# A change to a kernel

A Trainium2 kernel in Tile. Each change is traced through the code before it is run; then its result is given, and at the end why.

## The inputs

From the reference program:

~~~python
D_MODEL = 1024
BATCH = 1
SEQ = 1024
DEPTH = 1
DEC_BATCH = 1
DEC_SEQ = 512
PAST_LEN = 128
A_HEADS = 8
A_HEAD_DIM = 128
A_WIDTH = A_HEADS * A_HEAD_DIM
B_WIDTH = D_MODEL
CONV_WIDTH = 3
CHUNK = 64
EPS = 1e-6
F_MIN = 1e-20
SPLIT_WIDTHS = (A_WIDTH, A_WIDTH, A_WIDTH, A_WIDTH, A_WIDTH, B_WIDTH, B_WIDTH, B_WIDTH, B_WIDTH, D_MODEL, D_MODEL)
PROJ_WIDTH = sum(SPLIT_WIDTHS)
SPLIT_POINTS = tuple(sum(SPLIT_WIDTHS[:j + 1]) for j in range(len(SPLIT_WIDTHS) - 1))
kernel_name = "hgrn2_shortconv_gated_hybrid_encoder"
_drawn_inputs = setup_inputs
def setup_inputs(seed: int = 0) -> dict:
    key = jax.random.key(seed)
    ks = jax.random.split(key, 14)
    f32 = jnp.float32
    nrm = jax.random.normal
    return {
        "x_prompt": nrm(ks[0], (BATCH, SEQ, D_MODEL), f32),
        "x_sample": nrm(ks[1], (DEC_BATCH, DEC_SEQ, D_MODEL), f32),
        "norm_g": 1.0 + 0.05 * nrm(ks[2], (DEPTH, D_MODEL), f32),
        "w_in": nrm(ks[3], (DEPTH, D_MODEL, PROJ_WIDTH), f32) * (D_MODEL ** -0.5),
        "lb_fwd": 1.0 + 0.1 * nrm(ks[4], (DEPTH, A_WIDTH), f32),
        "lb_bwd": 1.0 + 0.1 * nrm(ks[5], (DEPTH, A_WIDTH), f32),
        "hnorm_g": 1.0 + 0.05 * nrm(ks[6], (DEPTH, A_WIDTH), f32),
        "conv_w": nrm(ks[7], (DEPTH, CONV_WIDTH, B_WIDTH), f32) * (CONV_WIDTH ** -0.5),
        "conv_b": 0.02 * nrm(ks[8], (DEPTH, B_WIDTH), f32),
        "w_a": nrm(ks[9], (DEPTH, A_WIDTH, D_MODEL), f32) * (A_WIDTH ** -0.5),
        "w_b": nrm(ks[10], (DEPTH, B_WIDTH, D_MODEL), f32) * (B_WIDTH ** -0.5),
        "w_o": nrm(ks[11], (DEPTH, D_MODEL, D_MODEL), f32) * (D_MODEL ** -0.5),
        "final_g": 1.0 + 0.05 * nrm(ks[12], (D_MODEL,), f32),
    }
def setup_inputs(seed=0):
    import zlib
    import numpy as np
    out = dict(_drawn_inputs(seed))
    spreads = {}
    factors = {'hnorm_g': 3.718, 'conv_b': 8.0}
    for name, (base, spread) in spreads.items():
        noise = np.random.default_rng([zlib.crc32(name.encode()), seed]).standard_normal(out[name].shape)
        drawn = base * np.exp(spread * noise) if base else spread * noise
        out[name] = __import__('jax').numpy.asarray(drawn.astype(out[name].dtype))
    for name, factor in factors.items():
        out[name] = (out[name] * factor).astype(out[name].dtype)
    return out
~~~

## The kernel

This version passes the check below. Parts that the changes do not touch are left out, as marked.

~~~python
from contextlib import ExitStack
from functools import partial
import numpy as np
import concourse.bass as bass
import concourse.tile as tile
from concourse import mybir
from concourse._compat import with_exitstack
F32 = mybir.dt.float32
F32R = mybir.dt.float32r
U8 = mybir.dt.uint8
AF = mybir.ActivationFunctionType
ALU = mybir.AluOpType
PSUM = bass.MemoryType.PSUM
DRAM = bass.MemoryType.DRAM
P = 128
D = 1024
NH = 8
KT = 8
TB = 512
CPB = TB // P
Q32 = 32
EPS = 1e-6
F_MIN = 1e-20
SMALL = (1, 2, 4, 8, 16)
LEVELS = SMALL + (32, 64)
SPLIT = {n: i * NH for i, n in enumerate(("q", "ff", "fb", "i", "za", "cB", "cC", "cx", "zb", "ga", "gb"))}
WARM = 14
PASSES = ((0, 0), (0, 1), (1, 0))
def ap(t, start, dims):
    full = t[:]
    return bass.AP(full.tensor, full.offset + start, [list(full.ap[0]), *[list(d) for d in dims]])
@with_exitstack
def trunk_kernel(ctx: ExitStack, tc: tile.TileContext, xs, w, outs, masks_d, ident_d):
    nc = tc.nc
    V, A, G, T = nc.vector, nc.scalar, nc.gpsimd, nc.tensor
    load = store = nc.sync.dma_start
    const = ctx.enter_context(tc.tile_pool(name="const", bufs=1))
    dram = ctx.enter_context(tc.tile_pool(name="dram", bufs=1, space=DRAM))
    x_p, x_s = xs
    x_tiles = [x_p[i * P:(i + 1) * P, :] for i in range(8)] + [x_s[i * P:(i + 1) * P, :] for i in range(4)]
    o_tiles = [outs[0][i * P:(i + 1) * P, :] for i in range(8)] + [outs[1][i * P:(i + 1) * P, :] for i in range(4)]
    ident = const.tile([P, P], F32, name="ident")
    neghalf = const.tile([P, CPB], F32, name="neghalf")
    V.memset(neghalf, -0.5)
    def split(hi, lo, src):
        A.activation(hi, src, AF.Copy)
        V.tensor_tensor(lo, src, hi.bitcast(F32), op=ALU.subtract)
    def mm_tokens(out, lhs, parts):
        for k in range(KT):
            for n, (a, b) in enumerate(PASSES):
                T.matmul(out, lhs(k, a), parts[k // 2][b][:, k % 2, :],
                         start=k == 0 and n == 0, stop=k == KT - 1 and n == 2)
    def mm_channels(out, whl, rhs):
        for k in range(KT):
            for n, (a, b) in enumerate(PASSES):
                T.matmul(out, whl[a][:, k, :], rhs(k, b), start=k == 0 and n == 0, stop=k == KT - 1 and n == 2)
    def rsqrt(pool, t, name):
        r = pool.tile(list(t.shape), F32, name=f"rs_{name}")
        G.tensor_tensor(r, t, neghalf[:, :t.shape[-1]], op=ALU.pow)
        return r
    def x_tile(pool, i):
        y = pool.tile([P, D], F32, name="x_sb", bufs=5)
        load(y, x_tiles[i])
        return y
    def normed(pool, i, gain, ahead=()):
        y = ahead.pop(0) if ahead else x_tile(pool, i)
        ss = pool.tile([P, 1], F32, name="ss")
        A.activation(pool.tile([P, D], F32, name="junk", bufs=1), y, AF.Square, scale=D ** -0.5, accum_out=ss)
        V.tensor_scalar_add(ss, ss, EPS)
        r = rsqrt(pool, ss, "x")
        for c in range(0, D, 512):
            V.scalar_tensor_tensor(y[:, c:c + 512], y[:, c:c + 512], r, gain[:, c:c + 512], op0=ALU.mult, op1=ALU.mult)
        return y
    keep = ctx.enter_context(tc.tile_pool(name="keep", bufs=1, reuse_waits="tile"))
    def slot(pool, i):
        return [pool.tile([P, 4, TB], F32R, name=f"s{i}_{x}") for x in "hl"]
    hs_d = dram.tile([P, KT, TB], F32, name="hs_d")
    v_d = dram.tile([12, P, D], F32, name="v_d")
    zg_d = dram.tile([NH, P, 2 * TB], F32, name="zg_d")
    ws_d = dram.tile([len(SPLIT) * NH, 2, P, KT, P], F32, name="ws_d")
    wv_d = dram.tile([2, P, KT, D], F32, name="wv_d")
    fkq_d = [dram.tile([NH, P, 5, TB], F32, name=f"fkq_d{t}") for t in range(2)]
    def by_block(name):
        p, q = dram.tile([KT, P, 2 * TB], F32, name=f"{name}_p"), dram.tile([KT, P, TB], F32, name=f"{name}_s")
        return [p, q], [p[:, :, 0:TB], p[:, :, TB:2 * TB], q]
    (cz_x, cz_d), (oz_x, oz_d), (pb_x, _), (m_x, _), (ga_x, ga_d), (gb_x, gb_d) = (
        by_block(n) for n in ("cz", "oz", "pb", "m", "sga", "sgb"))
    sg_d = {"ga": ga_d, "gb": gb_d}
    def gate_value(out, z, h):
        A.activation(out, z, AF.Sigmoid)
        V.scalar_tensor_tensor(out, z, hgc[:, h:h + 1], out, op0=ALU.mult, op1=ALU.mult)
    def forget(f, k, raw, d, h):
        A.activation(f, raw, AF.Sigmoid)
        A.activation(k, raw, AF.Sigmoid, scale=-1.0)
        V.tensor_scalar(f, f, omls[d][:, h:h + 1], lbs[d][:, h:h + 1], op0=ALU.mult, op1=ALU.add)
        V.tensor_scalar_max(f, f, F_MIN)
        V.tensor_scalar_mul(k, k, omls[d][:, h:h + 1])
    def conv(out, u, j):
        n = out.shape[-1]
        V.tensor_scalar(out, u[:, 1:1 + n], cw[:, 1, j:j + 1], cb[:, j:j + 1], op0=ALU.mult, op1=ALU.add)
        V.scalar_tensor_tensor(out, u[:, 0:n], cw[:, 0, j:j + 1], out, op0=ALU.mult, op1=ALU.add)
        V.scalar_tensor_tensor(out, u[:, 2:2 + n], cw[:, 2, j:j + 1], out, op0=ALU.mult, op1=ALU.add)
    outer, right, left, order_pe = (ExitStack() for _ in range(4))
    with ExitStack() as st:
        pool = lambda name, **k: st.enter_context(tc.tile_pool(name=name, **k))
        hp = pool("htp", bufs=1, reuse_waits="tile")
        B = {n: slot(keep if i < 2 else hp, i) for i, n in enumerate(("B11", "T2", "T3", "T1", "B21", "T4", "B22"))}
        vst, p0st = ExitStack(), ExitStack()
        wv, pv = (vst.enter_context(tc.tile_pool(name=n, bufs=1)) for n in ("wv", "pv"))
        psv = vst.enter_context(tc.tile_pool(name="psv", bufs=1, space=PSUM))
        p0 = p0st.enter_context(tc.tile_pool(name="p0", bufs=2, side="right"))
        B["B12"] = [pv.tile([P, 4, TB], F32R, name=f"B12_{s}") for s in "hl"]
        def transposed(y, half):
            tp = psv.tile([P, 4, P], F32, name="tp", bufs=4)
            for k in range(4):
                T.transpose(tp[:, k, :], y[:, (4 * half + k) * P:(4 * half + k + 1) * P], ident)
            return tp
        def pure(c):
            for t in range(2):
                y = normed(p0, t * CPB + c, gain, x_ahead)
                for half in range(2):
                    n, cols = f"B{half + 1}{t + 1}", slice(c * P, (c + 1) * P)
                    tp = transposed(y, half)
                    split(*(z[:, :, cols] for z in B[n]), tp)
        def mixed(k):
            t = wp.tile([P, 4, TB], F32, name="w2_raw", bufs=2)
            q = {n: t[:, i, :] for i, n in enumerate(("B11", "B12", "B21", "B22"))}
            for n in q:
                V.tensor_tensor(q[n], B[n][0][:, k, :].bitcast(F32), B[n][1][:, k, :].bitcast(F32), op=ALU.add)
            for n, x, y in (("B11", "B12", "B11"), ("B12", "B22", "B12"), ("B22", "B22", "B11"), ("B21", "B21", "B22")):
                V.tensor_tensor(q[n], q[x], q[y], op=ALU.subtract)
            for n, x in (("T2", "B22"), ("T3", "B12"), ("T1", "B11"), ("T4", "B21")):
                split(*(z[:, k, :] for z in B[n]), q[x])
        def value_weights(col):
            parts = []
            for k in range(0, KT, 2):
                hl = [wv.tile([P, 2, 256], F32R, name=f"v_{s}", bufs=7) for s in "hl"]
                raw = wv.tile([P, 2, 256], F32, name="v_raw", bufs=2)
                c0 = SPLIT["i"] * P + col
                load(raw, w["w_in"][k * P:(k + 2) * P, c0:c0 + 256].rearrange("(k p) c -> p k c", p=P))
                split(*hl, raw)
                parts += [[z[:, i, :] for z in hl] for i in range(2)]
            return parts
        def prompt_values(col, parts, c):
            for t in range(2):
                pp = psv.tile([P, 256], F32, name="pp", bufs=4)
                for k in range(KT):
                    for m, (a, b) in enumerate(PASSES):
                        T.matmul(pp, B[f"B{k // 4 + 1}{t + 1}"][a][:, k % 4, c * P:(c + 1) * P], parts[k][b],
                                 start=k == 0 and m == 0, stop=k == KT - 1 and m == 2)
                s = pv.tile([P, 256], F32, name="st", bufs=2)
                A.copy(s, pp)
                store(v_d[t * CPB + c, :, col:col + 256], s)
        gain = p0.tile([P, D], F32, name="gain", bufs=1)
        x_ahead = [x_tile(p0, 0)]
        load(ident, ident_d)
        load(gain, w["norm_g"].to_broadcast([P, D]))
        idle = p0.tile([P, P], F32, name="idle", bufs=1)
        V.memset(idle, 0.0)
        for n in range(WARM):
            T.matmul(psv.tile([P, 4, P], F32, name="tp", bufs=4)[:, 0, :], idle, idle, start=True, stop=True)
        pure(0)
        parts = value_weights(0)
        pure(1)
        prompt_values(0, parts, 0)
        for c in range(2, CPB):
            pure(c)
            prompt_values(0, parts, c - 1)
        prompt_values(0, parts, CPB - 1)
        parts = value_weights(256)
        for c in range(CPB):
            y = normed(p0, 8 + c, gain)
            for half in range(2):
                t = p0.tile([P, 4, P], F32, name="hs")
                A.copy(t, transposed(y, half))
                store(hs_d[:, 4 * half:4 * half + 4, c * P:(c + 1) * P], t)
            prompt_values(256, parts, c)
        lbs, omls = [], []
        for name, src in (("lbb", "lb_bwd"), ("lbf", "lb_fwd")):
            raw = const.tile([P, NH], F32, name=f"raw_{name}")
            load(raw, w[src].rearrange("o (h p) -> p (o h)", p=P))
            e = const.tile([P, NH], F32, name=f"e_{name}")
            V.tensor_tensor(e, raw, raw, op=ALU.subtract)
            A.activation(e, e, AF.Exp)
            r = const.tile([P, NH], F32, name=f"r_{name}")
            V.reciprocal(r, e)
            V.tensor_tensor(r, e, r, op=ALU.mult)
            lb = const.tile([P, NH], F32, name=name)
            V.tensor_tensor(lb, r, r, op=ALU.subtract)
            oml = const.tile([P, NH], F32, name=f"om_{name}")
            V.tensor_scalar(oml, lb, -1.0, 1.0, op0=ALU.mult, op1=ALU.add)
            lbs.append(lb)
            omls.append(oml)
        hgc = const.tile([P, NH], F32, name="hgc")
        load(hgc, w["hnorm_g"].rearrange("o (h p) -> p (o h)", p=P))
        cw = const.tile([P, 3, NH], F32, name="cw")
        load(cw, w["conv_w"].rearrange("o t (j p) -> p (o t) j", p=P))
        cb = const.tile([P, NH], F32, name="cb")
        load(cb, w["conv_b"].rearrange("o (j p) -> p (o j)", p=P))
        mk_f = const.tile([P, len(SMALL) * Q32], F32, name="mk_f")
        load(mk_f, masks_d)
        mk = const.tile([P, len(SMALL), Q32], U8, name="mk")
        V.tensor_copy(mk, mk_f.rearrange("p (l c) -> p l c", c=Q32))
        parts = value_weights(512)
        p0st.close()
        rp = outer.enter_context(tc.tile_pool(name="rp", bufs=1, side="right", reuse_waits="tile"))
        cs = right.enter_context(tc.tile_pool(name="cs", bufs=1, side="right", reuse_waits="tile"))
        wp = st.enter_context(tc.tile_pool(name="wpp", bufs=1, side="right", reuse_waits="tile"))
        for col in (512, 768):
            if col > 512:
                parts = value_weights(col)
            for c in range(CPB):
                prompt_values(col, parts, c)
                if c % 2 == 0:
                    mixed((col - 512) // 128 + c // 2)
        vst.close()
        cp, ps = pool("cp", bufs=1, reuse_waits="tile"), pool("psp", bufs=1, space=PSUM, reuse_waits="tile")
        def w2_parts(src):
            hl = [wp.tile([P, 4, P], F32R, name=f"w2_{s}", bufs=5) for s in "hl"]
            split(*hl, src)
            return hl
        def project2(n1, n2, j):
            raw = wp.tile([P, 4, TB], F32, name="w2_raw", bufs=2).rearrange("p (m a) (k c) -> p m (a k) c", m=2, c=P)
            for m, n in enumerate((n1, n2)):
                col = (SPLIT[n] + j) * P
                load(raw[:, m, :, :], w["w_in"][:, col:col + P].rearrange("(k p) c -> p k c", p=P))
            a11, a12, a21, a22 = (raw[:, m, 4 * k:4 * k + 4, :] for m in range(2) for k in range(2))
            S = cp.tile([P, 4, 4, P], F32, name="w2_S", bufs=1)
            s1, s2, s3, s4 = (S[:, i, :, :] for i in range(4))
# ... lines 230 to 232 left out
            V.tensor_tensor(s4, a12, s2, op=ALU.subtract)
            def parts(src, kept=None):
                hl = w2_parts(src)
                if kept:
                    for a, z in enumerate(hl):
                        store(ws_d[SPLIT[(n1, n2)[kept[0]]] + j, a, :, 4 * kept[1]:4 * kept[1] + 4, :], z.bitcast(F32))
                return hl
            def prod(src, b, kept=None):
                hl = parts(src, kept)
                bank = ps.tile([P, TB], F32, name="pp", bufs=8)
                for k in range(4):
                    for i, (x, y) in enumerate(PASSES):
                        T.matmul(bank, hl[x][:, k, :], B[b][y][:, k, :], start=k == 0 and i == 0, stop=k == 3 and i == 2)
                return bank
            def plus(out, src, b, t, kept=None):
                p = prod(src, b, kept)
                V.tensor_tensor(out, p, t, op=ALU.add)
                return p
            c11, c12, c21, c22 = (cp.tile([P, TB], F32, name="tmp", bufs=8) for _ in range(4))
            A.copy(c11, prod(a11, "B11", (0, 0)))
            plus(c12, s2, "T2", c11)
            plus(c21, s3, "T3", c12)
            p5 = plus(c22, s1, "T1", c21)
            V.tensor_tensor(c12, p5, c12, op=ALU.add)
            plus(c11, a12, "B21", c11, (0, 1))
            parts(a21, (1, 0))
            plus(c21, a22, "T4", c21, (1, 1))
            plus(c12, s4, "B22", c12)
            return (c11, c21), (c12, c22)
        for j in range(NH):
            for t, (q, z) in enumerate(project2("q", "za", j)):
                s = cp.tile([P, TB], F32, name="sg", bufs=4)
                A.copy(s, q)
                store(fkq_d[t][j, :, 4, :], s)
                s = cp.tile([P, TB], F32, name="sg", bufs=4)
                gate_value(s, z, j)
                store(zg_d[j, :, t * TB:(t + 1) * TB], s)
            for t, pr in enumerate(project2("ff", "fb", j)):
                for d, z in zip((1, 0), pr):
                    f = cp.tile([P, TB], F32, name="sg", bufs=4)
                    k = cp.tile([P, TB], F32, name="sk", bufs=2)
                    forget(f, k, z, d, j)
                    store(fkq_d[t][j, :, d, :], f)
                    store(fkq_d[t][j, :, 2 + d, :], k)
            cu = cp.tile([P, 2 * TB + 2], F32, name="cu")
            V.memset(ap(cu, 0, [[2 * TB + 1, 2], [1, 1]]), 0.0)
            for t, (x, c) in enumerate(project2("cx", "cC", j)):
                V.tensor_tensor(cu[:, 1 + t * TB:1 + (t + 1) * TB], x, c, op=ALU.mult)
            cv = cp.tile([P, 2 * TB], F32, name="cv")
            conv(cv, cu, j)
            for t, (b, z) in enumerate(project2("cB", "zb", j)):
                o = cv[:, t * TB:(t + 1) * TB]
                V.tensor_tensor(o, b, o, op=ALU.mult)
                s = cp.tile([P, TB], F32, name="sg", bufs=4)
                A.activation(s, z, AF.Sigmoid)
                V.tensor_tensor(s, z, s, op=ALU.mult)
                V.tensor_tensor(o, o, s, op=ALU.mult)
                store(cz_d[t][j], o)
            for half in range(2):
                cols = slice(half * TB, (half + 1) * TB)
                raw = cp.tile([P, TB], F32, name="v_raw")
                load(raw, w["w_in"][j * P:(j + 1) * P, SPLIT["i"] * P + half * TB:SPLIT["i"] * P + (half + 1) * TB])
                for a, z in enumerate(w2_parts(raw.rearrange("p (k c) -> p k c", c=P))):
                    store(wv_d[a, :, j, cols], z.rearrange("p k c -> p (k c)").bitcast(F32))
            if j == NH - 1:
                ahead = [rp.tile([P, 1024], F32, name="w_raw", bufs=2) for _ in range(2)]
                for a, z in enumerate(ahead):
                    load(z.rearrange("p (k c) -> p k c", c=P), ws_d[SPLIT["q"], a])
            for t, pr in enumerate(project2("ga", "gb", j)):
                for g, z in zip(("ga", "gb"), pr):
                    s = cp.tile([P, TB], F32, name="sg", bufs=4)
                    A.activation(s, z, AF.Sigmoid)
                    store(sg_d[g][t][j], s)
    opened = lambda stack, name, **k: stack.enter_context(tc.tile_pool(name=name, reuse_waits="tile", **k))
    with outer:
# ... lines 308 to 311 left out
        ps = opened(left, "psg", bufs=1, space=PSUM)
        order_pe.enter_context(tc.manual_schedule(engines={T.engine}))
        def gtile(name, shape, bufs=1):
            return gp.tile([P, *shape], F32, name=name, bufs=bufs)
        def bank(name, bufs, shape=(CPB, P)):
            return ps.tile([P, *shape], F32, name=name, bufs=bufs)
        class Group:
            def __init__(self, h, blocks):
                self.h, self.tbs, self.n = h, blocks, len(blocks) * CPB
                self.done = []
        class Block:
            def __init__(self, group, b):
                self.g, self.b, self.tb = group, b, group.tbs[b]
                self.F, self.K, self.q = gtile("F", [2, TB], 3), gtile("K", [2, TB], 3), gtile("q", [TB], 3)
        def loaded(group, b):
            k = Block(group, b)
            src = fkq_d[k.tb][group.h]
            load(k.F, src[:, 0:2, :])
            load(k.K, src[:, 2:4, :])
            load(k.q, src[:, 4, :])
            return k
        def decays(k):
            F, K, q = k.F, k.K, k.q
            k.Q = Q = gtile("Q", [2, TB], 3)
            V.scalar_tensor_tensor(Q, ap(q, 0, [[0, 2], [1, TB]]), float(P) ** -0.5, F, op0=ALU.mult, op1=ALU.mult)
            k.kd = gtile("kd", [TB], 2)
            V.tensor_tensor(k.kd, K[:, 0, :], K[:, 1, :], op=ALU.add)
            Ts = [(F, TB)]
            while Ts[-1][1] > CPB:
                t, m = Ts[-1]
                tn = gtile(f"T{TB * 2 // m}", [2, m // 2], 1 if m // 2 > CPB else 4)
                G.tensor_tensor(tn, ap(t, 0, [[m, 2], [2, m // 2]]), ap(t, 1, [[m, 2], [2, m // 2]]), op=ALU.mult)
                Ts.append((tn, m // 2))
            k.total = Ts[-1][0]
            k.cats = []
            for hs, (t, m) in zip(LEVELS, Ts):
                nb = TB // (2 * hs)
                cat = gtile("cat", [2, TB], 8)
                k.cats.append(cat)
                kall = ap(K, TB, [[2 * hs, nb], [hs - TB, 2], [1, hs]])
                qall = ap(Q, 0, [[2 * hs, nb], [hs + TB, 2], [1, hs]])
                A.copy(ap(cat, 0, [[2 * hs, nb], [hs, 2], [1, hs]]), kall)
                A.copy(ap(cat, TB, [[2 * hs, nb], [hs, 2], [1, hs]]), qall)
                V.tensor_tensor(kall, kall, ap(t, m + 1, [[2, nb], [-m - 1, 2], [0, hs]]), op=ALU.mult)
                V.tensor_tensor(qall, qall, ap(t, 1, [[2, nb], [m - 1, 2], [0, hs]]), op=ALU.mult)
        def score_products(k, levels):
            pairs = [(k.kd, k.q)] + [(c[:, 0, :], c[:, 1, :]) for c in k.cats[:6]]
            for li in levels:
                if li % 4 == 0:
                    k.sc.append(bank("sc", 2, (4, CPB, Q32)))
                kk, qq = pairs[li]
                for c in range(CPB):
                    for s in range(4):
                        o = c * P + s * Q32
                        t = c * P + (s ^ 1) * Q32 if li == 6 else o
                        T.matmul(k.sc[-1][s * Q32:(s + 1) * Q32, li % 4, c, :], kk[:, o:o + Q32], qq[:, t:t + Q32],
                                 start=True, stop=True)
        def near_scores(k):
            k.sc = []
            score_products(k, range(4))
            k.near = near = gtile("near", [CPB, Q32])
            A.activation(near, k.sc[0][:, 0, :, :], AF.Copy, scale=float(P) ** -0.5)
            for li in range(1, 4):
                pick(k, li)
        def pick(k, li):
            V.copy_predicated(k.near, mk[:, li - 1, :].unsqueeze(1).to_broadcast([P, CPB, Q32]),
                              k.sc[li // 4][:, li % 4, :, :])
        def scores(k):
            score_products(k, range(4, 7))
            for li in range(4, 6):
                pick(k, li)
            k.pt = pt = gtile("pt", [CPB, P], 3)
            for s in range(4):
                r, x = slice(s * Q32, (s + 1) * Q32), slice((s ^ 1) * Q32, ((s ^ 1) + 1) * Q32)
                A.copy(pt[r, :, x], k.sc[1][r, 2, :, :])
                A.copy(pt[r, :, r], k.near[r, :, :])
            far_scores(k)
        def far_scores(k):
            sc = bank("sc", 2, (CPB, 64))
            kk, qq = k.cats[6][:, 0, :], k.cats[6][:, 1, :]
            for c in range(CPB):
                for s in range(2):
                    o, t = c * P + s * 64, c * P + (1 - s) * 64
                    T.matmul(sc[s * 64:(s + 1) * 64, c, :], kk[:, o:o + 64], qq[:, t:t + 64], start=True, stop=True)
            for s in range(2):
                A.copy(k.pt[s * 64:(s + 1) * 64, :, (1 - s) * 64:(2 - s) * 64], sc[s * 64:(s + 1) * 64, :, :])
        def chunks_for(k, d):
            cs = [c for c in range(CPB) if (k.b * CPB + c < k.g.n - 1 if d else k.b * CPB + c > 0)]
            return cs, slice(cs[0], cs[-1] + 1)
        def transpose_keys(k):
            k.kT = []
            for d in (1, 0):
                cs, span = chunks_for(k, d)
                p = bank("u", 3)
                for c in cs:
                    T.transpose(p[:, c, :], k.K[:, d, c * P:(c + 1) * P], ident)
                kT = gtile("kT", [CPB, P], 2)
                A.copy(kT[:, span, :], p[:, span, :])
                k.kT.append(kT)
        def contributions(k):
            g = k.g
            if k.b == 0:
                g.us = gtile(f"us{g.n}", [2, g.n, P])
            for d, kT in zip((1, 0), k.kT):
                cs, span = chunks_for(k, d)
                p = bank("u", 3)
                for c in cs:
                    T.matmul(p[:, c, :], kT[:, c, :], g.v[:, k.b * CPB + c, :], start=True, stop=True)
                A.copy(g.us[:, d, k.b * CPB + span.start:k.b * CPB + span.stop, :], p[:, span, :])
            g.done.append(k)
        def states(g):
            us = g.us
            for d, cs in ((1, range(1, g.n - 1)), (0, range(g.n - 2, 0, -1))):
                for c in cs:
                    t = g.done[c // CPB].total[:, d, c % CPB:c % CPB + 1]
                    V.scalar_tensor_tensor(us[:, d, c, :], us[:, d, c + (1 - 2 * d), :], t, us[:, d, c, :],
                                           op0=ALU.mult, op1=ALU.add)
        def outputs(g, b):
            for k in g.done[b:b + 1]:
                p = bank("o", 1)
                for c in range(CPB):
                    n = k.b * CPB + c
                    cols = slice(c * P, (c + 1) * P)
                    mms = [(k.pt[:, c, :], g.v[:, n, :])]
                    if n > 0:
                        mms.append((k.Q[:, 1, cols], g.us[:, 1, n - 1, :]))
                    if n < g.n - 1:
                        mms.append((k.Q[:, 0, cols], g.us[:, 0, n + 1, :]))
                    for m, (l, r) in enumerate(mms):
                        T.matmul(p[:, c, :], l, r, start=m == 0, stop=m == len(mms) - 1)
                k.oz = oz = gtile("oz", [CPB, P], 3)
                ss = gtile("sso", [CPB], 2)
                for c in range(CPB):
                    A.activation(oz[:, c, :], p[:, c, :], AF.Square, accum_out=ss[:, c:c + 1])
                V.tensor_scalar(ss, ss, 1.0 / P, EPS, op0=ALU.mult, op1=ALU.add)
                r = rsqrt(gp, ss, "o")
                for c in range(CPB):
                    A.activation(oz[:, c, :], p[:, c, :], AF.Copy, scale=r[:, c:c + 1])
        def finish(g, b):
            for k in g.done[b:b + 1]:
                p = bank("u", 3)
                for c in range(CPB):
                    T.transpose(p[:, c, :], k.oz[:, c, :], ident)
                V.tensor_tensor(k.oz, p, g.zg[:, k.b * TB:(k.b + 1) * TB].rearrange("p (c t) -> p c t", c=CPB), op=ALU.mult)
                store(oz_d[k.tb][g.h], k.oz.rearrange("p c t -> p (c t)"))
        hT = [slot(keep, i) for i in range(2)]
        with tc.high_priority():
            for k in range(KT // 2):
                hl = [z[:, 2 * (k % 2):2 * (k % 2) + 2, :] for z in hT[k // 2]]
                raw = hl[1].bitcast(F32)
                load(raw, hs_d[:, 2 * k:2 * k + 2, :])
                split(*hl, raw)
        gate_tile = lambda: cs.tile([P, TB], F32, name="sg", bufs=2)
        sample = {}
        def parts_from(src, shape):
            hl = [wp.tile([P, 1024], F32R, name=f"w_{s}", bufs=5).rearrange("p (a b) -> p a b", a=shape[0]) for s in "hl"]
            for a, z in enumerate(hl):
                load(z.bitcast(F32), src[a])
            return hl
        def wide(half):
            def prepare():
                return [parts_from(wv_d[:, :, k:k + 2, half * 512:half * 512 + 512], (2, 512)) for k in range(0, KT, 2)]
            def multiply(parts):
                for c in range(CPB):
                    pp = ps_p.tile([P, TB], F32, name="pp", bufs=2)
                    mm_tokens(pp, lambda k, a: hT[k // 4][a][:, k % 4, c * P:(c + 1) * P], parts)
                    s = cp.tile([P, TB], F32, name="sg", bufs=2)
                    A.copy(s, pp)
                    store(v_d[8 + c, :, half * 512:(half + 1) * 512], s)
            return prepare, multiply
        def narrow(name, h):
            def prepare():
                if (name, h) == ("q", 0):
                    return [z.rearrange("p (k c) -> p k c", c=P).bitcast(F32R) for z in ahead]
                return parts_from(ws_d[SPLIT[name] + h], (KT, P))
            def multiply(whl):
                pp = ps_p.tile([P, TB], F32, name="pp", bufs=2)
                mm_channels(pp, whl, lambda k, b: hT[k // 4][b][:, k % 4, :])
                use(name, h, pp)
            return prepare, multiply
        def use(name, h, pp):
            if name == "q":
                g = Group(h, (2,))
                sample[h] = Block(g, 0)
                A.copy(sample[h].q, pp)
            elif name in ("ff", "fb"):
                d, k = int(name == "ff"), sample[h]
                forget(k.F[:, d, :], k.K[:, d, :], pp, d, h)
            elif name == "za":
                g = sample[h].g
                g.zg = gtile("zg", [TB], 2)
                gate_value(g.zg, pp, h)
            elif name == "cx":
                sample["cu"] = cu = cp.tile([P, TB + 2], F32, name="cu")
                V.memset(ap(cu, 0, [[TB + 1, 2], [1, 1]]), 0.0)
                A.copy(cu[:, 1:1 + TB], pp)
            elif name == "cC":
                cu = sample["cu"]
                V.tensor_tensor(cu[:, 1:1 + TB], pp, cu[:, 1:1 + TB], op=ALU.mult)
                sample["cv"] = cv = cp.tile([P, TB + 2], F32, name="cv")[:, 0:TB]
                conv(cv, cu, h)
            elif name == "cB":
                V.tensor_tensor(sample["cv"], pp, sample["cv"], op=ALU.mult)
            else:
                s = gate_tile()
                A.activation(s, pp, AF.Sigmoid)
                if name == "zb":
                    cv = sample["cv"]
                    V.tensor_tensor(s, pp, s, op=ALU.mult)
                    V.tensor_tensor(cv, cv, s, op=ALU.mult)
                    store(cz_d[2][h], cv)
# ... lines 523 to 530 left out
        AHEAD = 3
        def prepare(n):
            while todo and len(ready) < n:
                p, m = todo.pop(0)
                ready.append((m, p()))
        def unit():
            prepare(AHEAD + 1)
            if ready:
                m, x = ready.pop(0)
                m(x)
        def prompt_group(h):
            return Group(h, (0, 1))
        def values(g):
            g.v = gtile(f"v{g.n}", [g.n, P])
            src = v_d[0:8] if g.n == 8 else v_d[8:12]
            load(g.v, src[:, :, g.h * P:(g.h + 1) * P].rearrange("c p e -> p c e"))
        order = []
# ... lines 548 to 599 left out
        gate_tile = lambda: io.tile([P, TB], F32, name="io")
        def operands(O, names, rows):
            def step(k):
                r = [(None, None)] * 2
                for half in range(2):
                    if half == 1 or any(n not in ("B21", "B22") for n in names):
                        t = io.tile([P, 2, TB], F32, name="io")
                        load(t.rearrange("p a b -> p (a b)"), rows(4 * half + k))
                        r[half] = t[:, 0, :], t[:, 1, :]
                (b11, b12), (b21, b22) = r
                def part(n, src):
                    if n in names:
                        split(*(z[:, k, :] for z in O[n]), src)
                def minus(out, x, y, *users):
                    if any(n in names for n in users):
                        V.tensor_tensor(out, x, y, op=ALU.subtract)
                part("B11", b11)
                part("B21", b21)
                part("B22", b22)
                minus(b11, b12, b11, "T1", "T2", "T4")
                part("T1", b11)
                minus(b12, b22, b12, "T3")
                part("T3", b12)
                minus(b22, b22, b11, "T2", "T4")
                part("T2", b22)
                minus(b21, b21, b22, "T4")
                part("T4", b21)
            return [partial(step, k) for k in range(4)]
        def act_parts(src, *slots):
            res = []
            for k in range(KT):
                hl = [z[:, k % 4, :] for z in slots[k // 4]]
                raw = hl[1].bitcast(F32)
                load(raw, src[k])
                split(*hl, raw)
                res.append(hl)
            return res
        def raw_block(src):
            raw = rp.tile([P, 1024], F32, name="w_raw", bufs=2)
            load(raw.rearrange("p (k c) -> p k c", c=P), src)
            return raw
        def wide_parts(src):
            hl = [wp.tile([P, 1024], F32R, name=f"w_{x}", bufs=5) for x in "hl"]
            split(*(z[:, 0:src.shape[-1]] for z in hl), src)
            return hl
        def block_weights(mat, j):
            hl = wide_parts(raw_block(mat[:, j * P:(j + 1) * P].rearrange("(k p) c -> p k c", p=P)))
            return [z.rearrange("p (k c) -> p k c", c=P) for z in hl]
        halves = lambda t: (t[:, 0:TB], t[:, TB:2 * TB])
        class Rows:
            def __init__(self, srcs):
                self.raws = [raw_block(x) for x in srcs]
                self.S = None
            def sums(self, second):
                if self.S is None:
                    self.S = wk.tile([P, 2, 1024], F32, name="S")
# ... lines 656 to 665 left out
            def first(self):
                self.f = wide_parts(self.raws[0])
        def prepared(srcs):
            r = Rows(srcs(0))
            r.first()
            r.sums(0)
            r.sums(1)
            return r
        def products(O, last, r, srcs, use):
            i = 0
            while r.raws:
                r = two_blocks(O, r, partial(use, i), None if i else last, partial(srcs, i + 1))
                i += 1
        def two_blocks(O, r, use, last, later):
            def prod(hl, half, n):
                bank = ps.tile([P, TB], F32, name="pw", bufs=5)
                for k in range(4):
                    for i, (x, y) in enumerate(PASSES):
                        c = half * TB + k * P
                        T.matmul(bank, hl[x][:, c:c + P], O[n][y][:, k, :], start=k == 0 and i == 0, stop=k == 3 and i == 2)
                return bank
            def plus(out, p, t):
                V.tensor_tensor(out, p, t, op=ALU.add)
            c11, c12, c21 = (wk.tile([P, TB], F32, name="c", bufs=6) for _ in range(3))
# ... lines 690 to 710 left out
        def plain(whl, act):
            pp = ps.tile([P, TB], F32, name="pw", bufs=5)
            mm_channels(pp, whl, lambda k, b: act[k][b])
            return pp
        def weights_ahead(name, steps):
            whl = [block_weights(w[name], j) for j in range(3)]
            yield None
            for j in range(NH):
                if j + 3 < NH:
                    whl.append(block_weights(w[name], j + 3))
                yield j, whl.pop(0)
                if j % 2 == 0 and steps:
                    steps.pop(0)()
        def branch_b_sample(blocks, act):
            for j, whl in blocks:
                s = io.tile([P, TB], F32, name="io")
                load(s, gb_x[1][j])
                V.tensor_tensor(s, plain(whl, act), s, op=ALU.mult)
                store(pb_x[1][j], s)
        def branch_prompt(name, O, last, finish_block, pb=None):
            s = {}
            def srcs(i):
                js = range(2 * i, min(2 * i + 2, NH))
                for j in js:
                    yield w[name][:, j * P:(j + 1) * P].rearrange("(k p) c -> p k c", p=P)
                for j in js:
                    s[j] = io.tile([P, 2, TB], F32, name="io")
                    load(s[j].rearrange("p a b -> p (a b)"), (gb_x if name == "w_b" else ga_x)[0][j])
                    if name == "w_a":
                        pb[j] = io.tile([P, 2, TB], F32, name="io")
                        load(pb[j].rearrange("p a b -> p (a b)"), pb_x[0][j])
            def use(i, m, t, c, more):
                m += 2 * i
                u = wk.tile([P, TB], F32, name="sum", bufs=2)
                V.tensor_tensor(u, more, c, op=ALU.add)
                finish_block(m, t, s[m], u)
            r = prepared(srcs)
            products(O, last, r, srcs, use)
        def branch_b_prompt(O, last):
            left_of = {}
            def block(m, t, s, u):
                V.tensor_tensor(s[:, t, :], u, s[:, t, :], op=ALU.mult)
                left_of[m] = left_of.get(m, 0) + 1
                if left_of[m] == 2:
                    store(pb_x[0][m], s.rearrange("p a b -> p (a b)"))
            branch_prompt("w_b", O, last, block)
        def branch_a_prompt(O, last):
            pb = {}
            def block(m, t, s, u):
                V.tensor_tensor(u, u, s[:, t, :], op=ALU.mult)
                V.tensor_tensor(s[:, t, :], u, pb[m][:, t, :], op=ALU.add)
                left_of[m] = left_of.get(m, 0) + 1
                if left_of[m] == 2:
                    store(m_x[0][m], s.rearrange("p a b -> p (a b)"))
            left_of = {}
            branch_prompt("w_a", O, last, block, pb)
        def branch_a_sample(blocks, act):
            for j, whl in blocks:
                both = io.tile([P, 2, TB], F32, name="io")
                s, s2 = both[:, 0, :], both[:, 1, :]
                load(s, ga_x[1][j])
                load(s2, pb_x[1][j])
                V.tensor_tensor(s, plain(whl, act), s, op=ALU.mult)
                V.tensor_tensor(s, s, s2, op=ALU.add)
                store(m_x[1][j], s)
        def output(O, last):
            xt, ss, halves = {}, {}, {}
            def srcs(i):
                ns = range(2 * i, min(2 * i + 2, 12))
                for n in ns:
                    yield (m_x[0] if n < 8 else m_x[1])[:, :, n % 8 * P:(n % 8 + 1) * P].rearrange("k p c -> p k c")
                for n in ns:
                    xt[n], ss[n] = io.tile([P, 2, TB], F32, name="io"), wk.tile([P, 2], F32, name="ssf", bufs=4)
                    load(xt[n].rearrange("p a b -> p (a b)"), x_tiles[n])
            def use(i, m, h, c, more):
# ... lines 786 to 789 left out
                A.activation(ps.tile([P, TB], F32, name="junk"), x, AF.Square, scale=D ** -0.5, accum_out=ss[n][:, h:h + 1])
# ... lines 791 to 800 left out
        FIRST, LAST = ("B11", "T1", "T2", "T3", "T4"), ("B21", "B22")
        def first_operands(slots, rows):
            O = dict(zip(FIRST, slots))
            return O, operands(O, FIRST, rows)
        def last_operands(O, slots, rows):
            O |= dict(zip(LAST, slots))
            for step in operands(O, LAST, rows):
                step()
# ... lines 809 to 817 left out
        fg = wk.tile([P, D], F32, name="fg")
# ... lines 819 to 834 left out
def _masks():
    s, t = np.arange(P)[:, None] % Q32, np.arange(Q32)[None, :]
    return np.concatenate(
        [((s // (2 * h) == t // (2 * h)) & (s // h != t // h)).astype(np.float32) for h in SMALL], axis=1)
def kernel(**inputs):
# ... lines 840 to 843 left out
    def put(name, a):
        a = np.ascontiguousarray(a)
        arrays[f"in_{name}"] = a
        aps[name] = nc.dram_tensor(f"in_{name}", a.shape, mybir.dt.from_np(a.dtype), kind="ExternalInput").ap()
# ... lines 848 to 856 left out
    outs = [nc.dram_tensor(f"out_{i}", s, F32, kind="ExternalOutput").ap() for i, s in enumerate(((1024, D), (512, D)))]
# ... lines 858 to 862 left out
~~~

## The check

Each version is built for the chip and then run in the instruction-level simulator with its race detector on. The run must end, and the outputs must be finite and agree with the reference within bounds. A version can fail by a data race, a semaphore race, a deadlock, NaN or inf, wrong values, a read of memory that it has not written, or a refusal by the build. The simulator fills memory that was never written with NaN and refuses most reads of bytes that still belong to an earlier tile. Tile gives a tile its slot at its first write; tiles of one tag take their slots in the order in which the code first writes them, while other ready work may be reordered; a deadlock over slots is found when the kernel is built. The race detector takes semaphore waits and drains, with what follows from them, as order. Queue order serves between TensorE's matmuls and transposes, except in the row-tile case below; on another engine it does not order a compute instruction's write after an earlier compute instruction's read, whatever the distance. It also counts as data races, when nothing orders them, two engines on one PSUM bank and 32-partition quadrant, reads included; two matmuls from different row tiles of one tiling mode into one bank and quadrant; and two Pool instructions in which different Q7 cores both read or both write the same 16 partitions, the cores being counted from each operand's start partition. A wait on an engine's compute instruction covers its earlier compute instructions. Most reads of SBUF or PSUM bytes last written under another tensor's name are refused, padding included.

## Change 1, to the kernel above

~~~diff
--- before.py
+++ after.py
@@ -24,7 +24,7 @@
 SMALL = (1, 2, 4, 8, 16)
 LEVELS = SMALL + (32, 64)
 SPLIT = {n: i * NH for i, n in enumerate(("q", "ff", "fb", "i", "za", "cB", "cC", "cx", "zb", "ga", "gb"))}
-WARM = 14
+WARM = 8
 PASSES = ((0, 0), (0, 1), (1, 0))
 def ap(t, start, dims):
     full = t[:]
@@ -58,19 +58,6 @@
         r = pool.tile(list(t.shape), F32, name=f"rs_{name}")
         G.tensor_tensor(r, t, neghalf[:, :t.shape[-1]], op=ALU.pow)
         return r
-    def x_tile(pool, i):
-        y = pool.tile([P, D], F32, name="x_sb", bufs=5)
-        load(y, x_tiles[i])
-        return y
-    def normed(pool, i, gain, ahead=()):
-        y = ahead.pop(0) if ahead else x_tile(pool, i)
-        ss = pool.tile([P, 1], F32, name="ss")
-        A.activation(pool.tile([P, D], F32, name="junk", bufs=1), y, AF.Square, scale=D ** -0.5, accum_out=ss)
-        V.tensor_scalar_add(ss, ss, EPS)
-        r = rsqrt(pool, ss, "x")
-        for c in range(0, D, 512):
-            V.scalar_tensor_tensor(y[:, c:c + 512], y[:, c:c + 512], r, gain[:, c:c + 512], op0=ALU.mult, op1=ALU.mult)
-        return y
     keep = ctx.enter_context(tc.tile_pool(name="keep", bufs=1, reuse_waits="tile"))
     def slot(pool, i):
         return [pool.tile([P, 4, TB], F32R, name=f"s{i}_{x}") for x in "hl"]
@@ -110,18 +97,32 @@
         psv = vst.enter_context(tc.tile_pool(name="psv", bufs=1, space=PSUM))
         p0 = p0st.enter_context(tc.tile_pool(name="p0", bufs=2, side="right"))
         B["B12"] = [pv.tile([P, 4, TB], F32R, name=f"B12_{s}") for s in "hl"]
-        def transposed(y, half):
+        xt, rn = {}, {}
+        def x_load(i):
+            xt[i] = p0.tile([P, D], F32, name="x_sb", bufs=5)
+            load(xt[i], x_tiles[i])
+        def square(i):
+            ss = p0.tile([P, 1], F32, name="ss", bufs=4)
+            A.activation(p0.tile([P, D], F32, name="junk", bufs=1), xt[i], AF.Square, scale=D ** -0.5, accum_out=ss)
+            V.tensor_scalar_add(ss, ss, EPS)
+            rn[i] = p0.tile([P, 1], F32, name="rs_x", bufs=4)
+            G.tensor_tensor(rn[i], ss, neghalf[:, 0:1], op=ALU.pow)
+        def scaled(i, half):
+            y = xt[i][:, half * TB:(half + 1) * TB]
+            V.scalar_tensor_tensor(y, y, rn[i], gain[:, half * TB:(half + 1) * TB], op0=ALU.mult, op1=ALU.mult)
+        def transposed(i, half):
             tp = psv.tile([P, 4, P], F32, name="tp", bufs=4)
             for k in range(4):
-                T.transpose(tp[:, k, :], y[:, (4 * half + k) * P:(4 * half + k + 1) * P], ident)
+                T.transpose(tp[:, k, :], xt[i][:, (4 * half + k) * P:(4 * half + k + 1) * P], ident)
             return tp
-        def pure(c):
-            for t in range(2):
-                y = normed(p0, t * CPB + c, gain, x_ahead)
-                for half in range(2):
-                    n, cols = f"B{half + 1}{t + 1}", slice(c * P, (c + 1) * P)
-                    tp = transposed(y, half)
-                    split(*(z[:, :, cols] for z in B[n]), tp)
+        def tile_parts(i, half, tp):
+            cols = slice(i % CPB * P, (i % CPB + 1) * P)
+            if i < 8:
+                split(*(z[:, :, cols] for z in B[f"B{half + 1}{i // CPB + 1}"]), tp)
+            else:
+                t = p0.tile([P, 4, P], F32, name="hs")
+                A.copy(t, tp)
+                store(hs_d[:, 4 * half:4 * half + 4, cols], t)
         def mixed(k):
             t = wp.tile([P, 4, TB], F32, name="w2_raw", bufs=2)
             q = {n: t[:, i, :] for i, n in enumerate(("B11", "B12", "B21", "B22"))}
@@ -131,50 +132,104 @@
                 V.tensor_tensor(q[n], q[x], q[y], op=ALU.subtract)
             for n, x in (("T2", "B22"), ("T3", "B12"), ("T1", "B11"), ("T4", "B21")):
                 split(*(z[:, k, :] for z in B[n]), q[x])
-        def value_weights(col):
-            parts = []
-            for k in range(0, KT, 2):
-                hl = [wv.tile([P, 2, 256], F32R, name=f"v_{s}", bufs=7) for s in "hl"]
-                raw = wv.tile([P, 2, 256], F32, name="v_raw", bufs=2)
-                c0 = SPLIT["i"] * P + col
-                load(raw, w["w_in"][k * P:(k + 2) * P, c0:c0 + 256].rearrange("(k p) c -> p k c", p=P))
-                split(*hl, raw)
-                parts += [[z[:, i, :] for z in hl] for i in range(2)]
-            return parts
-        def prompt_values(col, parts, c):
-            for t in range(2):
-                pp = psv.tile([P, 256], F32, name="pp", bufs=4)
-                for k in range(KT):
-                    for m, (a, b) in enumerate(PASSES):
-                        T.matmul(pp, B[f"B{k // 4 + 1}{t + 1}"][a][:, k % 4, c * P:(c + 1) * P], parts[k][b],
-                                 start=k == 0 and m == 0, stop=k == KT - 1 and m == 2)
-                s = pv.tile([P, 256], F32, name="st", bufs=2)
-                A.copy(s, pp)
-                store(v_d[t * CPB + c, :, col:col + 256], s)
+        parts = [[[z[:, k % 4, :] for z in B["T1" if k < 4 else "T3"]] for k in range(KT)],
+                 [[wv.tile([P, TB], F32R, name=f"v_{s}", bufs=KT) for s in "hl"] for k in range(KT)]]
+        raws = {}
+        def value_load(half, k):
+            raws[half, k] = p0.tile([P, TB], F32, name="v_raw", bufs=8)
+            c0 = SPLIT["i"] * P + half * TB
+            load(raws[half, k], w["w_in"][k * P:(k + 1) * P, c0:c0 + TB])
+        def value_parts(half, k):
+            split(*parts[half][k], raws[half, k])
+        def value_products(i, half, pp, ks):
+            for k in ks:
+                for m, (a, b) in enumerate(PASSES):
+                    T.matmul(pp, B[f"B{k // 4 + 1}{i // CPB + 1}"][a][:, k % 4, i % CPB * P:(i % CPB + 1) * P],
+                             parts[half][k][b], start=k == 0 and m == 0, stop=k == KT - 1 and m == 2)
+        def bank_v():
+            return psv.tile([P, TB], F32, name="pp", bufs=4)
+        def values_out(i, half, pp):
+            s = pv.tile([P, TB], F32, name="st", bufs=2)
+            A.copy(s, pp)
+            store(v_d[i, :, half * TB:(half + 1) * TB], s)
+        tiles = [[0], [1], [2], [3], [4], [5, 8], [6, 9], [7, 10], [11]]
+        flat = sum(tiles, [])
+        def next_loads(n):
+            for i in flat[len(xt):len(xt) + n]:
+                x_load(i)
+        order = ExitStack()
+        order.enter_context(tc.manual_schedule(engines={T.engine, A.engine, V.engine}))
+        next_loads(1)
+        gain_row = [pv.tile([P, TB], F32, name="st", bufs=2)[0:1, :] for _ in range(2)]
+        for c, g in enumerate(gain_row):
+            nc.scalar.dma_start(g, w["norm_g"][:, c * TB:(c + 1) * TB])
+        nc.scalar.dma_start(ident, ident_d)
+        value_load(0, 0)
+        value_load(0, 1)
+        next_loads(1)
+        for k in range(2, KT):
+            value_load(0, k)
+        next_loads(3)
+        idle = p0.tile([P, P], F32, name="idle", bufs=1)
+        V.memset(idle, 1.0)
         gain = p0.tile([P, D], F32, name="gain", bufs=1)
-        x_ahead = [x_tile(p0, 0)]
-        load(ident, ident_d)
-        load(gain, w["norm_g"].to_broadcast([P, D]))
-        idle = p0.tile([P, P], F32, name="idle", bufs=1)
-        V.memset(idle, 0.0)
-        for n in range(WARM):
-            T.matmul(psv.tile([P, 4, P], F32, name="tp", bufs=4)[:, 0, :], idle, idle, start=True, stop=True)
-        pure(0)
-        parts = value_weights(0)
-        pure(1)
-        prompt_values(0, parts, 0)
-        for c in range(2, CPB):
-            pure(c)
-            prompt_values(0, parts, c - 1)
-        prompt_values(0, parts, CPB - 1)
-        parts = value_weights(256)
-        for c in range(CPB):
-            y = normed(p0, 8 + c, gain)
-            for half in range(2):
-                t = p0.tile([P, 4, P], F32, name="hs")
-                A.copy(t, transposed(y, half))
-                store(hs_d[:, 4 * half:4 * half + 4, c * P:(c + 1) * P], t)
-            prompt_values(256, parts, c)
+        def warm(n):
+            for _ in range(n):
+                T.matmul(psv.tile([P, 4, P], F32, name="tp", bufs=4)[:, 0, :], idle, idle, start=True, stop=True)
+        def spread(c):
+            g = psv.tile([P, TB], F32, name="pp", bufs=4)
+            T.matmul(g, idle[0:1, :], gain_row[c], start=True, stop=True)
+            return g
+        warm(WARM)
+        g = [spread(0), spread(1)]
+        V.tensor_copy(gain[:, 0:TB], g[0])
+        square(0)
+        scaled(0, 0)
+        t0 = transposed(0, 0)
+        V.tensor_copy(gain[:, TB:], g[1])
+        scaled(0, 1)
+        t1 = transposed(0, 1)
+        value_parts(0, 0)
+        tile_parts(0, 0, t0)
+        value_parts(0, 1)
+        tile_parts(0, 1, t1)
+        value_parts(0, 2)
+        square(1)
+        value_parts(0, 3)
+        scaled(1, 0)
+        value_parts(0, 4)
+        scaled(1, 1)
+        def step(i, cut):
+            now, then = (tiles[i + n] if i + n < len(tiles) else [] for n in (1, 2))
+            pp = bank_v()
+            if i:
+                for n in then:
+                    square(n)
+            value_products(i, 0, pp, range(cut))
+            tps = [(n, half, transposed(n, half)) for n in now for half in range(2)]
+            if i == 0:
+                for k in range(5, KT):
+                    value_parts(0, k)
+            for x in tps:
+                tile_parts(*x)
+            next_loads(sum(map(len, tiles[:i + 2])) + 5 - len(xt))
+            if i == 0:
+                for n in then:
+                    square(n)
+            for n in then:
+                scaled(n, 0)
+                scaled(n, 1)
+            if i > 1:
+                for k in range(i - 2, KT if i == 7 else i - 1):
+                    value_load(1, k)
+                    value_parts(1, k)
+            value_products(i, 0, pp, range(cut, KT))
+            values_out(i, 0, pp)
+        step(0, 6)
+        for i in range(1, 8):
+            step(i, 4)
+        order.close()
+        order.enter_context(tc.manual_schedule(engines={T.engine}))
         lbs, omls = [], []
         for name, src in (("lbb", "lb_bwd"), ("lbf", "lb_fwd")):
             raw = const.tile([P, NH], F32, name=f"raw_{name}")
@@ -201,18 +256,17 @@
         load(mk_f, masks_d)
         mk = const.tile([P, len(SMALL), Q32], U8, name="mk")
         V.tensor_copy(mk, mk_f.rearrange("p (l c) -> p l c", c=Q32))
-        parts = value_weights(512)
         p0st.close()
         rp = outer.enter_context(tc.tile_pool(name="rp", bufs=1, side="right", reuse_waits="tile"))
         cs = right.enter_context(tc.tile_pool(name="cs", bufs=1, side="right", reuse_waits="tile"))
         wp = st.enter_context(tc.tile_pool(name="wpp", bufs=1, side="right", reuse_waits="tile"))
-        for col in (512, 768):
-            if col > 512:
-                parts = value_weights(col)
-            for c in range(CPB):
-                prompt_values(col, parts, c)
-                if c % 2 == 0:
-                    mixed((col - 512) // 128 + c // 2)
+        for n, i in enumerate((4, 5, 6, 7, 0, 1, 2, 3)):
+            pp = bank_v()
+            value_products(i, 1, pp, range(KT))
+            values_out(i, 1, pp)
+            if n in (0, 1, 3, 4):
+                mixed((0, 1, None, 2, 3)[n])
+        order.close()
         vst.close()
         cp, ps = pool("cp", bufs=1, reuse_waits="tile"), pool("psp", bufs=1, space=PSUM, reuse_waits="tile")
         def w2_parts(src):
~~~

### Trace

1. Hunks in order.
- `WARM` goes from 14 to 8: fewer writes to the `tp` banks.
- `x_tile` and `normed` leave. `x_load`, `square`, `scaled`, `transposed(i, half)` and `tile_parts` replace them (p0 tags `x_sb` 5, `ss` 4, `rs_x` 4, `junk` 1, `hs` 2).
- Value weights become `parts[half][k]`: half 0 lives in slices of `B["T1"]` and `B["T3"]`, half 1 in 16 `wv` tiles. Raw loads use `v_raw` with 8 slots in p0; `st` and `pp` widen to 512 columns.
- The gain is broadcast by a one-row matmul into `pp`. `ident` and the gain row load from the ACT queue.
- `manual_schedule` fixes the order on PE, ACT and DVE, and `step(i, cut)` interleaves products, transposes, splits and loads.
- The tail loop runs half 1 over token tiles 4..7 then 0..3, with `mixed(0..3)` between.

2. Warm-up and gain. `V.memset(idle, 1.0)` precedes the eight matmuls, whose results nobody reads. `spread(c)` multiplies `idle[0:1, :]` (K=1, M=128) with `gain_row[c]`, one row of 512 fp32 values, into one 2 KiB bank. Every partition then receives 1.0 × gain. `V.tensor_copy(gain[:, 0:TB], g[0])` reads a single PSUM input, which is legal. The rows of `st` are written by `nc.scalar.dma_start(g, ...)` first. This closes.

3. x slots, five of them. The preamble loads tiles 0, then 1, then 2, 3, 4.
- Step 0: `sum = 2`, 2+5−5 = 2, loading 5 and 8 into the slots of 0 and 1. Tile 0 was transposed before the step, tile 1 by `tps` in it.
- Step 1: 3+5−7 = 1, tile 6 after tile 2.
- Step 2: tile 9. Step 3: tile 7.
- Step 4: 7+5−10 = 2, tiles 10 and 11, after `now = [5, 8]`.
- Steps 5 to 7 slice past the end of `flat` and load nothing.

Each `then` tile is loaded at least one step before it is squared: [6, 9] at step 4 came from steps 1 and 2. At most two `ss`/`rs_x` pairs are live between `square` and `scaled`. No slot cycle appears here.

4. Space, in KiB per partition.
- `B` has seven slots of 16 in keep and hp: 112.
- pv: `B12` 16 and `st` 4. wv: 16 × 2 = 32.
- p0: `x_sb` 20, `junk` 4, `gain` 4, `hs` 4, `v_raw` 16, `idle` 0.5, plus small columns.

That is 114688 + 20480 + 32768 + 49664 = 217600 bytes, about 212.5, and about 2 for const. The Trainium skill's SBUF page gives 224 active and about 208 after the descriptor scratch. The passing version, while wv, pv, `wpp`, `rp` and `cs` are all open, needs 112 + 32 + 18 + 36 + 8 + 8 = about 214 plus const if each pool holds its full space. That exceeds 208 too, suggesting that the scratch is not reserved in full. The setup in `kernel` is left out, so this stays a modest doubt rather than a finding.

5. Preamble weights. `value_load(0, 0..7)` fills all eight `v_raw` slots. Before `step(0, 6)` the calls are `value_parts(0, 0)`, `(0, 1)`, `(0, 2)`, `(0, 3)`, `(0, 4)`. So `parts[0][0..4]` are written: T1 slices 0 to 3 and T3 slice 0. T3 slices 1 to 3 hold nothing.

6. Step 0, by hand. `now = [1]`, `then = [2]`. `if i:` is false. Next comes `value_products(i, 0, pp, range(cut))` with cut = 6, so k = 0, 1, 2, 3, 4, 5. Is `parts[0][5]` written by then? It is `z[:, 1, :]` of both `B["T3"]` tiles. Its writer is `for k in range(5, KT): value_parts(0, k)`, which the code reaches only after `value_products` and after the transposes. Nothing else has written T3: `mixed`, its other writer, runs in the tail.

The three passes for k = 5 therefore read T3 high, T3 low and T3 high again, slice 1, with no earlier write. Tile derives dependencies from code order, so this is a read followed by a write. `value_parts(0, 5)` has to wait for the matmuls; the matmuls do not wait for it. PE is in `manual_schedule`, so its order is as written. The read is certain on every schedule, and no earlier tile was placed in hp.

7. Could those bytes be harmless? The rest of step 0, `range(6, KT)`, does not repeat k = 5. The never-written fill is NaN, and the product is accumulated into the bank of token tile 0, copied by `values_out(0, 0, pp)` and stored to `v_d`. The fault is therefore an unwritten read that would also carry NaN forward.

8. The later steps. Steps 1 to 7 use cut 4 with all of half 0 written. Step 2 loads and splits `(1, 0)`, step 6 `(1, 4)`, step 7 `(1, 5..7)`, so all of half 1 is ready for the tail. At step 7 token tile 7 was split in step 6 and `now = [11]` writes `hs_d`. In the tail `mixed` overwrites T1 and T3 after every half-0 product, and Tile orders these as writes after reads. These close.

9. Deadlock? At step 0 PE runs k = 0..5, then four `tp` users are not exceeded (two transposes). ACT and DVE wait only for PE instructions already issued. There is no cycle.

10. Weighing. One fault is certain: at `step(0, 6)` the k = 5 matmuls read T3 slice 1 before `value_parts(0, 5)` writes it. The space doubt is only possible. The forecast is a read of never-written memory, with NaN as the neighbouring label should it be reported by its effect.

Verdict before the run: it reads memory that it has not written, or goes out of bounds (chance of passing: 3 in 100).

### Result

The version read memory that it had not written, or went out of bounds.

~~~text
RuntimeError: Attempt to read data for sbuf tensor s2_h_92 (id: 12) accessed memory that's uninitialized
~~~

## Trying a fix

Step 6 found this. In `s2_h_92`, `s2_h` is the high tile of "T3", index 2 of the enumeration that calls `slot`; its slice 1 is `parts[0][5]`. A repair must keep k = 5 behind `value_parts(0, 5)`; cut 5 does so and matches `range(5, KT)`.

~~~diff
--- before.py
+++ after.py
@@ -226,5 +226,5 @@
             value_products(i, 0, pp, range(cut, KT))
             values_out(i, 0, pp)
-        step(0, 6)
+        step(0, 5)
         for i in range(1, 8):
             step(i, 4)
~~~

With cut 5 the first products read only k = 0 to 4, all written in the preamble; k = 5 to 7 follow `value_parts`. The accumulation still starts at k = 0 and stops at k = 7, and no tile or slot is added. The build already accepted the space. A later fault that the first one hid is the remaining risk, since the run stopped early; steps 1 to 7 recount cleanly. Chance of passing: 90 in 100.

The patched version passed the check.

The pass confirms the cut as the fault and shows that the first fault hid no later one that the check finds; the patched version was not run on a chip. The patch cures the read by order: the k = 5 products now follow their split. It gives up three matmuls that step 0 issued ahead of its transposes. Calling `value_parts(0, 5)` before `step(0, 6)`, with the loop begun at 6, is another place to mend, not run.

## Why change 1 failed

Tile takes dependencies from the order of the code, so a read written before its producer does not wait for it, and `manual_schedule` also fixes that order on the tensor engine. Before the change, `value_weights` split every k and returned the whole list before `prompt_values` read it.

A chip would compute with undefined data (not run): the matmuls would add products of whatever SBUF held into `pp`, which goes to `v_d`.

The trace in hindsight. The verdict before the run was right. Steps 5 and 6 decided it and hold: five written parts against a cut of 6. Step 4 left a space doubt because the setup in `kernel` is left out. The patched version keeps the same tiles, and its pass settles that the build finds room. The pass also bears out steps 3, 8 and 9 under the check. Step 7's NaN in an output was not seen, since the simulator refused the read first.

To carry over. When a software-pipelined loop is split at a cut, compare the cut of each trip with the count of operand parts that the code has written before the products up to that cut, in the preamble or earlier in the loop. A producer placed after the read cannot serve it.
